# A change to a kernel

A Trainium2 kernel in raw Bass. Each change is traced through the code before it is run; then its result is given, and at the end why.

## The inputs

From the reference program:

~~~python
D_MODEL = 1024
BATCH = 1
SEQ = 1024
DEPTH = 1
DEC_BATCH = 1
DEC_SEQ = 256
PAST_LEN = 128
N_ATT_HEADS = 4
ATT_HEAD_DIM = 64
ATT_V_DIM = 2 * ATT_HEAD_DIM
ROT_DIM = ATT_HEAD_DIM // 4
ROPE_THETA = 500000.0
Q_BLOCK = 128
ATT_QK_W = N_ATT_HEADS * 2 * ATT_HEAD_DIM
ATT_V_W = N_ATT_HEADS * ATT_V_DIM
HY_WIDTH = 512
FILTER_EMB = 33
FILTER_HIDDEN = 64
DECAY_TARGET = 1e-2
FAST_DECAY_PCT = 0.3
SLOW_DECAY_PCT = 1.5
N_BRANCH = 2
IN_W = 2 * ATT_QK_W + ATT_V_W + 3 * HY_WIDTH + N_BRANCH * D_MODEL
N_MEM = 256
X_HEADS = 4
X_HEAD_DIM = D_MODEL // X_HEADS
N_EXPERTS = 16
EC_CAPACITY_FACTOR = 2
EXPERT_FF = 1024
EPS = 1e-6
kernel_name = "hybrid_diffattn_hyena_ec_encoder"
F32 = jnp.float32
~~~

The reference program's inputs, by name, type and shape:

~~~text
x_prompt: float32 [1, 1024, 1024]
x_sample: float32 [1, 256, 1024]
mem_prompt: float32 [1, 256, 1024]
mem_sample: float32 [1, 256, 1024]
norm_mix: float32 [1, 1024]
w_in: float32 [1, 1024, 5120]
lambda_q1: float32 [1, 64]
lambda_k1: float32 [1, 64]
lambda_q2: float32 [1, 64]
lambda_k2: float32 [1, 64]
subln: float32 [1, 128]
w_br_attn: float32 [1, 512, 1024]
hy_conv_w: float32 [1, 3, 1536]
hy_conv_b: float32 [1, 1536]
filt_w1: float32 [1, 33, 64]
filt_b1: float32 [1, 64]
filt_w2: float32 [1, 64, 64]
filt_b2: float32 [1, 64]
filt_w3: float32 [1, 64, 1024]
filt_freq: float32 [1, 64]
filt_bias: float32 [1, 512]
w_br_hyena: float32 [1, 512, 1024]
w_out: float32 [1, 1024, 1024]
norm_x: float32 [1, 1024]
norm_mem: float32 [1, 1024]
w_xq: float32 [1, 1024, 1024]
w_xkv: float32 [1, 1024, 2048]
w_xo: float32 [1, 1024, 1024]
norm_ffn: float32 [1, 1024]
w_router: float32 [1, 1024, 16]
w_exp_gate: float32 [1, 16, 1024, 1024]
w_exp_up: float32 [1, 16, 1024, 1024]
w_exp_down: float32 [1, 16, 1024, 1024]
norm_final: float32 [1024]
~~~

## The kernel

This version passes the check below. Parts that the changes do not touch are left out, as marked.

~~~python
from contextlib import ExitStack
import numpy as np
import concourse.bass as bass
from concourse import mybir
F32 = mybir.dt.float32
U32 = mybir.dt.uint32
BF16 = mybir.dt.bfloat16
ACT = mybir.ActivationFunctionType
ALU = mybir.AluOpType
AX = mybir.AxisListType
P = 128
D = 1024
KD = D // P
LP, LS = 1024, 256
T = LP + LS
NTP, NTS = LP // P, LS // P
NT = NTP + NTS
CHUNKS = [(0, 512), (512, 512), (1024, 256)]
HEADS, DH, DV = 4, 64, 128
# ... lines 20 to 25 left out
NMEM = 256
XH, XD = 4, 256
NE, FF = 16, 1024
CP, CS = 2 * LP // NE, 2 * LS // NE
CE = CP + CS
# ... lines 31 to 37 left out
V_MIX, V_X, V_MEM, V_FFN = 0, 8, 16, 24
V_CW, V_CB, V_FB, V_SUB, V_FREQ, V_B1, V_B2 = 32, 68, 80, 84, 85, 86, 87
NV = 88
def shape_tables():
# ... lines 42 to 58 left out
    def transforms(n):
        k = 2 * np.arange(n // 2) + 1
        even, odd = np.arange(0, n, 2), np.arange(1, n, 2)
        return np.stack([
            g(np.pi * ((t[:, None] * k[None, :]) % (4 * n)) / (2 * n))
            for g, t in ((np.cos, even), (np.cos, odd), (np.sin, even), (np.sin, odd))
        ])
    def rows(m):
        kinds, n, w = m.shape
        return np.ascontiguousarray(m.reshape(kinds, n // P, P, w).transpose(2, 0, 1, 3).astype(f))
    tp, ts = transforms(LP), transforms(LS)
    back = [0, 2, 1, 3]
    inv = ROT // 2
    freq = (f(500000.0) ** (-np.arange(0, ROT, 2).astype(f) / f(ROT))).astype(f)
    ang = (np.arange(LP).astype(f)[None, :] * freq[:, None]).astype(f)
    cos, sin = np.ones((P, LP), f), np.zeros((P, LP), f)
    perm = np.zeros((P, P), f)
    for c in range(2):
        a = DH * c
        cos[a:a + inv], cos[a + inv:a + ROT] = np.cos(ang), np.cos(ang)
        sin[a:a + inv], sin[a + inv:a + ROT] = np.sin(ang), np.sin(ang)
        for d in range(inv):
            perm[a + inv + d, a + d] = -1.0
            perm[a + d, a + inv + d] = 1.0
    return {
# ... lines 84 to 90 stand in the diff
        self.eng, self.sem, self.base, self.n = eng, sem, 0, 0
    def inc(self, ins):
        ins.then_inc(self.sem, 1)
        self.n += 1
    def value(self):
        return self.base + self.n
    def wait(self):
        self.eng.wait_ge(self.sem, self.base + self.n)
    def enter(self, i, per):
        self.start, self.per = self.base + self.n, per
        self.base, self.n = i * per + (self.start - per), 0
# ... lines 102 to 108 stand in the diff
inv_mm  inv_used hz_ready wv_in v_mm v_ready lam_in  lam_sum lam_exp lam_ready
wq_in wk_in rope_in qk_mm raw_qk pm_mm  q_roped k_roped k_zero
s_mm  smax_ready exp_ready  w_ready w_tr wt_ready pv_mm o_ready
 sub_sum sub_root sub_ready sub_tr at_ready
mg_in_0 mg_in_1 mg_mm mg_sig  m_ready wo_in xr_in wo_mm x1_ready
# ... lines 114 to 120 stand in the diff
    def rows_of(p, s, t, n):
        return (p if t < n else s)[(t % n) * P:(t % n + 1) * P, :]
    x_rows = [rows_of(a["x_prompt"][0], a["x_sample"][0], t, NTP) for t in range(NT)]
    out_rows = [rows_of(out_p[0], out_s[0], t, NTP) for t in range(NT)]
    mem_rows = [rows_of(a["mem_prompt"][0], a["mem_sample"][0], t, 2) for t in range(4)]
    w_in = a["w_in"][0]
    acc = nc.dram_tensor("residual_rows", [T, D], F32, kind="Internal").ap()
    hn = nc.dram_tensor("normed_rows", [T, D], F32, kind="Internal").ap()
    acc_quarters = acc.rearrange("t (j n) -> (t j) n", j=4)
    with ExitStack() as ctx:
        sem = {n: ctx.enter_context(nc.semaphore(n)) for n in SEMS}
        arena = ctx.enter_context(nc.sbuf_tensor("arena", [P, 204 * 256], F32))
        PS = ctx.enter_context(nc.psum_tensor("banks", [P, 8, 512], F32))
        def at(kb, *dims):
            n = int(np.prod(dims))
            v = arena[:, int(kb * 256):int(kb * 256) + n]
            if len(dims) == 2:
                v = v.rearrange("p (a b) -> p a b", a=dims[0])
            if len(dims) == 3:
                v = v.rearrange("p (a b c) -> p a b c", a=dims[0], b=dims[1])
            return v
        def small(name, shape, dt=F32):
            return ctx.enter_context(nc.sbuf_tensor(name, shape, dt))
        vec, ident, perm = small("vec", [P, NV]), small("ident_sb", [P, P]), small("perm_sb", [P, P])
# ... lines 145 to 150 left out
        rw = small("rw", [P, KD, NE])
        idx_p, idx_s, idx_q = small("idx_p", [P, NE], U32), small("idx_s", [CS, NE], U32), small("idx_q", [P, NE], U32)
        gates = small("gates", [P, 2, NE])
        now_p, now_s = small("now_p", [P, 1], U32), small("now_s", [CS, 1], U32)
# ... lines 155 to 164 left out
        HACC, HAB = at(186, 2, HY), at(192, 4, HY).rearrange("p (r s) c -> p r s c", r=2)
        XS = [at(182 + 4 * i, D) for i in range(3)]
        XN = [at(194 + 4 * i, D) for i in range(2)]
# ... lines 168 to 175 left out
        V, AO, AT = at(80, NT, HY), at(60, NT, HY), at(100, HEADS, T)
        WV, COS, SIN = at(120, KD, HY), at(136, LP), at(140, LP)
        PP = [[at(120 + 8 * i + 4 * c, LP) for c in range(2)] for i in range(2)]
        WT = [at(144 + 4 * i, KD, P) for i in range(2)]
        WQ, WK = at(160, KD, P), at(164, KD, P)
        QKRAW, RT = [at(168, T), at(173, T)], at(178, T)
        QK = [[at(100 + 5 * i, T) for i in range(3)], [at(184 + 5 * i, T) for i in range(3)]]
        LAMV = at(152, 4, DH)
        SQ = at(120, NT, HY)
        MT = at(60, KD, T)
# ... lines 186 to 189 left out
        X = at(0, NT, D)
        MEMT, MS = at(40, KD, 2 * NMEM), [at(56, D), at(116, D)]
        U2T = at(136, KD, T)
        XQW, XKW = [at(100 + 8 * b, KD, P) for b in range(2)], [at(104 + 8 * b, KD, P) for b in range(2)]
        QX, KX = at(60, KD, T), at(120, KD, 2 * NMEM)
        WXV, VM = [at(176, KD, 512), at(136, KD, 512)], at(100, 4, D)
        XP, PT = [at(176 + 4 * i, XH, NMEM) for i in range(2)], [at(184 + 4 * i, 2 * XH, P) for i in range(2)]
# ... lines 197 to 206 stand in the diff
        SL = at(122, 2, CE)
        YP, YS = at(124, D), at(128, 256)
        GROW = at(130, D)
        FIN = [at(4 * t, D) for t in range(NT)]
        def blocked(dram, c0, n):
            return dram[:, bass.ds(c0, n)].rearrange("(k p) c -> p k c", p=P)
        def bank4(b):
            return PS[:, b, :].rearrange("p (a c) -> p a c", a=4)
        def wide(v, n):
            return v.unsqueeze(2).to_broadcast([v.shape[0], v.shape[1], n])
# ... lines 217 to 224 left out
        N_MEM, N_X, N_FFN = NT, NT + 4, 2 * NT + 4
        NORMED = N_FFN + NT
        tiles = [slice(t * P, (t + 1) * P) for t in range(NT)]
        def keys(i):
            return (0, LP) if i < NTP else (LP, LS)
        def w_blocks(i):
            return (2 * i if i < NTP else 2 * NTP + (i - NTP)), (2 if i < NTP else 1)
        W_HEAD = 2 * NTP + NTS
        SUB_BANKS = (2, 3, 6, 7)
        UNITS = HEADS * NT
        XORDER = list(range(NTP, NT)) + list(range(NTP))
# ... lines 236 to 241 stand in the diff
            before, groups = w_blocks(u % NT)
            return W_HEAD * (u // NT) + before, groups
        RAW_JOBS = [[(0, 0)], [(1, 0)], [(0, 1)], [(1, 1)], [(0, 2), (1, 2)]]
# ... lines 245 to 252 left out
        def _(sp):
            sp.wait_ge(sem["vec_zero"], 1)
            n_vec = 0
            for row, v, r in ((V_MIX, a["norm_mix"], 8), (V_X, a["norm_x"], 8), (V_MEM, a["norm_mem"], 8),
                              (V_FFN, a["norm_ffn"], 8), (V_CB, a["hy_conv_b"], 12), (V_FB, a["filt_bias"], 4),
                              (V_SUB, a["subln"], 1)):
                sp.dma_start(VROW[row:row + r, :], v[0].rearrange("(r c) -> r c", c=P)).then_inc(sem["vec_in"], 16)
            sp.dma_start(VROW[V_CW:V_CW + 36, :], a["hy_conv_w"][0].rearrange("k (r c) -> (k r) c", c=P)).then_inc(sem["vec_in"], 16)
            for row, v in ((V_FREQ, a["filt_freq"]), (V_B1, a["filt_b1"]), (V_B2, a["filt_b2"])):
                sp.dma_start(VROW[row:row + 1, 0:FH], v).then_inc(sem["vec_in"], 16)
            sp.dma_start(ident[:, :], a["ident"]).then_inc(sem["const_in"], 16)
            sp.dma_start(perm[:, :], a["perm"]).then_inc(sem["const_in"], 16)
            sp.dma_start(FEAT[0:EMB, :], a["feat"]).then_inc(sem["feat_in"], 16)
            sp.dma_start(W1F[0:EMB, 0:FH], a["filt_w1"][0]).then_inc(sem["feat_in"], 16)
            sp.dma_start(W2F[0:FH, 0:FH], a["filt_w2"][0]).then_inc(sem["feat_in"], 16)
            sp.dma_start(W3F[0:FH, :], a["filt_w3"][0]).then_inc(sem["feat_in"], 16)
            sp.dma_start(DEC, a["decay"]).then_inc(sem["decay_in"], 16)
            sp.dma_start(FWD, a["fwd_p"]).then_inc(sem["fwd_in"], 16)
            sp.dma_start(FWDS, a["fwd_s"].rearrange("p a b c -> p (a b) c")).then_inc(sem["fwd_in"], 16)
            sp.dma_start(rw[:, :, :], blocked(a["w_router"][0], 0, NE)).then_inc(sem["wr_in"], 16)
# ... lines 273 to 284 left out
            sp.dma_start(INV, a["inv_p"]).then_inc(sem["inv_in"], 16)
            sp.dma_start(INVS, a["inv_s"].rearrange("p a b c -> p (a b) c")).then_inc(sem["inv_in"], 16)
            sp.wait_ge(sem["dft_mm"], 40)
            for g in range(HG):
                if g == 2:
                    sp.dma_start(WV, blocked(w_in, COL_V, HY)).then_inc(sem["wv_in"], 16)
                    sp.dma_start(COS, a["rope_cos"]).then_inc(sem["rope_in"], 16)
                    sp.dma_start(SIN, a["rope_sin"]).then_inc(sem["rope_in"], 16)
# ... lines 293 to 296 left out
            for h in range(HEADS):
# ... lines 298 to 306 left out
                sp.dma_start(wa, blocked(a["w_br_attn"][0], B * P, P)).then_inc(s, 16)
                sp.dma_start(wh, blocked(a["w_br_hyena"][0], B * P, P)).then_inc(s, 16)
            sp.wait_ge(sem["q_roped"], 3 * HEADS)
# ... lines 310 to 315 stand in the diff
            sp.dma_start(WO[0], blocked(a["w_out"][0], 0, 512)).then_inc(sem["wo_in"], 16)
            with sp.Fori(1, KD // 2) as c:
                for b in range(2):
# ... lines 319 to 323 left out
            sp.dma_start(X[:, 0:NTP, :], a["x_prompt"][0].rearrange("(t p) d -> p t d", p=P)).then_inc(sem["xr_in"], 16)
            sp.dma_start(X[:, NTP:NT, :], a["x_sample"][0].rearrange("(t p) d -> p t d", p=P)).then_inc(sem["xr_in"], 16)
# ... lines 326 to 357 left out
            for t in range(NT):
                sp.wait_ge(sem["x2_ready"], X2_AT[t])
                s = "acc_out" if t < NTP else "acc_out_s"
                sp.dma_start(acc[tiles[t], :], X[:, t, :]).then_inc(sem[s], 16)
                sp.wait_ge(sem["xn_ready"], N_FFN + t + 1)
                sp.dma_start(hn[tiles[t], :], XN[t % 2]).then_inc(sem[f"hn_out_{t % 2}"], 16)
# ... lines 364 to 366 left out
            sp.wait_ge(sem["acc_out_s"], 16 * NTS)
            sp.wait_ge(sem["xo2_mm"], 2 * NT)
            sp.wait_ge(sem["rt_mm"], NT)
            expert_halves(0, True, (2, 3, 4, 5))
            sp.dma_start(GROW, a["norm_final"].unsqueeze(0).to_broadcast([P, D])).then_inc(sem["gain_in"], 16)
            with sp.Fori(1, NE) as e:
                expert_halves(e, False, range(6))
            sp.wait_ge(sem["gu_mm"], 8 * NE)
            sp.wait_ge(sem["scatter_p"], 16 * NE)
            sp.wait_ge(sem["scatter_s"], 16 * NE)
# ... lines 377 to 383 left out
        def _(pool):
            taps = Count(pool, sem["h_pool"])
            for r in range(NT):
                pool.wait_ge(sem["h_dve"], taps_at(r)[1])
                taps.inc(pool.tensor_tensor(SF[:, r, :], TAP[:, r % 2, 0, :], TAP[:, r % 2, 1, :], ALU.add))
                taps.inc(pool.tensor_tensor(DF[:, r, :], TAP[:, r % 2, 0, :], TAP[:, r % 2, 1, :], ALU.subtract))
            pool.wait_ge(sem["dft_mm"], 40)
            for n, v in enumerate(("lambda_q1", "lambda_k1", "lambda_q2", "lambda_k2")):
                pool.dma_start(LAMV[:, n, :], a[v].to_broadcast([P, DH])).then_inc(sem["lam_in"], 16)
            def gather(e, first):
                if not first:
                    pool.wait_ge(sem["gather_p"], e * 16)
                    pool.wait_ge(sem["gather_s"], e * 16)
                pool.tensor_copy(now_p[:, :], idx_p[:, bass.ds(e, 1)]).then_inc(sem["col_ready"], 1)
                pool.tensor_copy(now_s[:, :], idx_s[:, bass.ds(e, 1)]).then_inc(sem["col_ready"], 1)
                if not first:
                    pool.wait_ge(sem["xe_tr"], e * 3)
                pool.wait_ge(sem["col_ready"], e * 2 + 2)
                pool.tensor_tensor(turn[:, :], ones[:, 0:1], ones[:, 0:1], ALU.mult)
                pool.indirect_dma_start(XE, None, hn, bass.IndirectOffsetOnAxis(ap=now_p[:, 0:1], axis=0)).then_inc(sem["gather_p"], 16)
                pool.indirect_dma_start(XES, None, hn, bass.IndirectOffsetOnAxis(ap=now_s[:, 0:1], axis=0)).then_inc(sem["gather_s"], 16)
            def scatter(e, first):
                if not first:
                    pool.wait_ge(sem["scatter_p"], e * 16)
                    pool.wait_ge(sem["scatter_s"], e * 16)
                pool.tensor_copy(out_p_idx[:, :], idx_p[:, bass.ds(e, 1)]).then_inc(sem["scol_ready"], 1)
                pool.tensor_copy(out_q_idx[:, :], idx_q[:, bass.ds(e, 1)]).then_inc(sem["scol_ready"], 1)
                pool.wait_ge(sem["scol_ready"], e * 2 + 2)
                pool.wait_ge(sem["y_out"], e * 3 + 3)
                pool.tensor_tensor(turn[:, :], ones[:, 0:1], ones[:, 0:1], ALU.mult)
                pool.indirect_dma_start(acc, bass.IndirectOffsetOnAxis(ap=out_p_idx[:, 0:1], axis=0), YP, None,
# ... lines 415 to 421 stand in the diff
            pool.wait_ge(sem["acc_out_s"], 16 * NTS)
            gather(0, True)
            gather(1, False)
            scatter(0, True)
            with pool.Fori(1, NE - 1) as e:
                gather(e + 1, False)
                scatter(e, False)
            scatter(NE - 1, False)
        @block.tensor
        def _(pe):
            def product(out, pairs):
                for n, (l, r) in enumerate(pairs):
                    last = pe.matmul(out, l, r, start=(n == 0), stop=(n == len(pairs) - 1))
                return last
            def wait(name, v):
                pe.wait_ge(sem[name], v)
            wait("vec_in", 16 * 11)
            wait("const_in", 32)
            pe.transpose(PS[:, 0, 0:NV], VROW[0:NV, :], ident[0:NV, 0:NV]).then_inc(sem["vec_tr"], 1)
            wait("feat_in", 64)
            wait("vec_ready", 1)
            for layer, (w, h) in enumerate(((W1F, FEAT), (W2F, H1))):
                if layer:
                    wait("sin_ready", 1)
                for n, (c0, cn) in enumerate(CHUNKS):
                    product(PS[:, n, 0:cn], [(w, h[:, c0:c0 + cn])]).then_inc(sem["mlp_mm"], 1)
            wait("sin_ready", 2)
            for r in range(NT):
# ... lines 450 to 453 left out
                product(PS[:, b + 1, :], [(H2[:, tiles[r]], W3F[:, HY:2 * HY])]).then_inc(sem["h_mm"], 1)
            wait("sums_ready", 1)
            for s in range(2):
                for g in range(HG):
                    last = product(PS[:, 0, 4 * s + g:4 * s + g + 1], [(HACC[:, s, tiles[g]], ones[:, 0:1])])
            last.then_inc(sem["norm_mm"], 1)
            def dft(q, even, odd):
# ... lines 461 to 464 left out
                for kind in (0, 2, 1, 3):
# ... lines 466 to 470 left out
                    product(PS[:, b + kind, :], pairs).then_inc(sem["dft_mm"], 1)
            wait("h_pool", 2 * NT)
            wait("fwd_in", 32)
# ... lines 474 to 476 left out
            def turn_rows(q):
                wait("xn_ready", q + 1)
                for half in range(2):
                    if q >= 1:
                        wait("ut_ready", 2 * (q - 1) + half + 1)
                    for k in range(4):
                        last = pe.transpose(PS[:, 6 + half, k * P:(k + 1) * P], XN[q % 2][:, tiles[4 * half + k]], ident[:, :])
                    last.then_inc(sem["xn_tr"], 1)
# ... lines 485 to 492 left out
            def turn_z(g):
                wait("z_ready", g + 1)
                for part, (n0, n1) in enumerate(((0, 4), (4, 8), (8, 10))):
# ... lines 496 to 499 left out
                    for r in range(n0, n1):
                        base, odd = (256 * (r % 4), r // 4) if r < NTP else (LP, r - NTP)
                        last = pe.transpose(PS[:, 6 + part % 2, (r - n0) * P:(r - n0 + 1) * P],
# ... lines 503 to 519 left out
            for g in range(HG):
# ... lines 521 to 532 left out
                for odd in range(2):
                    last = product(PS[:, 5, odd * P:(odd + 1) * P],
                                   [(KS[:, 4, 2 * odd + s, tiles[g]], INVS[:, 2 * odd + s, :]) for s in range(2)])
                last.then_inc(sem["inv_mm"], 1)
            def project_job(h, j):
# ... lines 538 to 549 left out
                for n, (part, chunk) in enumerate(RAW_JOBS[j]):
                    c0, cn = CHUNKS[chunk]
                    last = product(PS[:, job_bank(h, j), n * cn:(n + 1) * cn],
                                   [((WQ, WK)[part][:, k, :], UT[:, k, c0:c0 + cn]) for k in range(KD)])
                last.then_inc(sem["qk_mm"], 1)
            def turn_job(h, j):
# ... lines 556 to 559 left out
                for n, (part, chunk) in enumerate(TURN_JOBS[j]):
                    c0, cn = CHUNKS[chunk]
                    last = product(PS[:, job_bank(h, j), n * cn:(n + 1) * cn], [(perm[:, :], QKRAW[part][:, c0:c0 + cn])])
                last.then_inc(sem["pm_mm"], 1)
            def scores(u):
# ... lines 565 to 571 left out
                for c, kk in enumerate(both):
                    if u >= 1:
                        wait("exp_ready", 2 * (u - 1) + c + 1)
                    for n in range(0, kn, 512):
                        m = min(512, kn - n)
                        last = product(PS[:, 2 * c + n // 512, 0:m], [(q[:, tiles[i]], kk[:, k0 + n:k0 + n + m])])
                    last.then_inc(sem["s_mm"], 1)
            def turn_map(u):
                before, groups = turned(u)
                wait("w_ready", u + 1)
                for g in range(groups):
                    if u >= 1:
                        wait("wt_ready", turned(u - 1)[0] + min(g + 1, turned(u - 1)[1]))
                    for m in range(4 * g, min(4 * g + 4, keys(u % NT)[1] // P)):
                        last = pe.transpose(PS[:, 4 + g, (m % 4) * P:(m % 4 + 1) * P], PP[u % 2][0][:, tiles[m]], ident[:, :])
# ... lines 587 to 630 left out
            for q in range(3 * HEADS):
# ... lines 632 to 634 left out
                for t in range(4 * n, min(4 * n + 4, NT)):
                    last = pe.transpose(PS[:, SUB_BANKS[q % 4], (t % 4) * P:(t % 4 + 1) * P], AO[:, t, tiles[h]], ident[:, :])
# ... lines 637 to 669 left out
            def cross_project(B, b, first):
# ... lines 671 to 684 left out
                product(PS[:, 4 * b + 3, :], [(XKW[b][:, k, :], MEMT[:, k, :]) for k in range(KD)]).then_inc(sem["xb_mm"], 1)
# ... lines 686 to 692 left out
            for q in range(8):
# ... lines 694 to 697 left out
                product(PS[:, q % 4, :], [(MEMT[:, k, tiles[m]], WXV[n][:, k, :]) for k in range(KD)]).then_inc(sem["vm_mm"], 1)
            def cross_scores(i):
# ... lines 700 to 703 left out
                for hx in range(XH):
                    last = product(PS[:, 2 * (i % 2) + hx // 2, (hx % 2) * NMEM:(hx % 2 + 1) * NMEM],
                                   [(QX[:, 2 * hx + j, tiles[t]], KX[:, 2 * hx + j, m0:m0 + NMEM]) for j in range(2)])
                last.then_inc(sem["xs_mm"], 1)
            def cross_turn(i):
                wait("xp_ready", i + 1)
                for half in range(2):
                    if i >= 1:
                        wait("pt_ready", 2 * (i - 1) + half + 1)
                    for o in range(4 * half, 4 * half + 4):
                        last = pe.transpose(PS[:, 4 + half, (o % 4) * P:(o % 4 + 1) * P],
                                            XP[i % 2][:, o // 2, (o % 2) * P:(o % 2 + 1) * P], ident[:, :])
                    last.then_inc(sem["xp_tr"], 1)
            def cross_values(i):
                m0 = 0 if XORDER[i] < NTP else 2
                wait("pt_ready", 2 * i + 2)
                for half in range(2):
                    if i >= 1:
                        wait("ot_ready", 2 * (i - 1) + half + 1)
                    for o in range(4 * half, 4 * half + 4):
                        hx = o // 2
                        last = product(PS[:, 6 + half, (o % 4) * P:(o % 4 + 1) * P],
                                       [(VM[:, m0 + j, tiles[o]], PT[i % 2][:, 2 * hx + j, :]) for j in range(2)])
                    last.then_inc(sem["xo_mm"], 1)
            def cross_project_out(q):
# ... lines 729 to 731 left out
                if q >= 4:
                    wait("x2_ready", q - 3 if q < XO_PROMPT + 2 else q - 1)
                product(PS[:, xo_bank(q), :], [(OT[:, k, tiles[t]], WXO[n][:, k, :]) for k in range(KD)]).then_inc(sem["xo2_mm"], 1)
# ... lines 735 to 744 left out
                    cross_project_out(0)
                cross_turn(i)
            cross_project_out(1)
# ... lines 748 to 759 stand in the diff
                if q in X2_AT:
                    turn_rows(N_FFN + X2_AT.index(q))
                if q - 1 in X2_AT:
                    route(X2_AT.index(q - 1))
# ... lines 764 to 770 stand in the diff
                    turn_rows(N_FFN + NTP)
# ... lines 772 to 785 stand in the diff
                if not first:
                    wait("xet_ready", e * 3)
                for half in range(2):
                    for k in range(4 * half, 4 * half + 4):
                        last = pe.transpose(PS[:, 3 + half, (k % 4) * P:(k % 4 + 1) * P], XE[:, tiles[k]], ident[:, :])
                    last.then_inc(sem["xe_tr"], 1)
                for k in range(KD):
                    last = pe.transpose(PS[:, 5, k * CS:(k + 1) * CS], XES[:, tiles[k]], ident[0:CS, 0:CS])
                last.then_inc(sem["xe_tr"], 1)
            def gate_up(e, first):
                wait("xet_ready", e * 3 + 3)
                for f in range(FF // P):
# ... lines 798 to 800 left out
                    if not (first and f < 3):
                        wait("he_ready", e * 8 + (f - 2))
                    for part, w in enumerate((WG, WU)):
                        last = product(PS[:, f % 3, part * CE:(part + 1) * CE],
                                       [(w[f // 4][:, k, tiles[f % 4]], XET[:, k, :]) for k in range(KD)])
                    last.then_inc(sem["gu_mm"], 1)
            def down(e, first, last_one):
# ... lines 808 to 810 left out
                for n in range(2):
                    wait(f"ed{n}", e * 16 + 16)
                    product(PS[:, 6 + n, :], [(HE[:, f, 0:CP], WD[n][:, f, :]) for f in range(FF // P)]).then_inc(sem["dn_mm"], 1)
                if not last_one:
                    wait("xet_ready", e * 3 + 6)
                for f in range(FF // P):
                    for j in range(4):
                        last = pe.matmul(PS[CS * j:CS * (j + 1), 5, 0:256], HE[:, f, CP:CE],
                                         WD[j // 2][:, f, (j % 2) * 256:(j % 2 + 1) * 256],
                                         start=(f == 0), stop=(f == FF // P - 1), tile_position=(0, CS * j))
                last.then_inc(sem["dn_mm"], 1)
# ... lines 822 to 833 left out
        def _(act):
# ... lines 835 to 837 left out
            for r in range(NT):
                act.wait_ge(sem["h_dve"], taps_at(r)[1])
                if r >= 2:
                    act.wait_ge(sem["dve_step"], 14 + taps_summed(r - 2))
# ... lines 842 to 862 left out
            def raw_out(b, raw, first_bank):
                for n, off in enumerate((1, 513, LP + 3)):
                    cn = CHUNKS[n][1]
                    act.wait_ge(sem["hy_mm"], 3 * b + n + 1)
                    last = act.copy(raw[:, off:off + cn], PS[:, first_bank + n, 0:cn])
# ... lines 868 to 888 left out
            def raw_out_job(h, j):
# ... lines 890 to 893 left out
                for n, (part, chunk) in enumerate(RAW_JOBS[j]):
                    c0, cn = CHUNKS[chunk]
                    last = act.copy(QKRAW[part][:, c0:c0 + cn], PS[:, job_bank(h, j), n * cn:(n + 1) * cn])
# ... lines 897 to 999 left out
        def _(dve):
# ... lines 1001 to 1003 left out
            dve.memset(eps[:, :], EPS).then_inc(sem["vec_zero"], 1)
            dve.wait_ge(sem["vec_tr"], 1)
            dve.tensor_copy(vec[:, :], PS[:, 0, 0:NV]).then_inc(sem["vec_ready"], 1)
            dve.wait_ge(sem["vec_ready"], 1)
            c = step = Count(dve, sem["dve_step"])
# ... lines 1009 to 1025 left out
            dve.wait_ge(sem["decay_in"], 16)
            for r in range(NT):
# ... lines 1028 to 1039 left out
                into = HACC[:, r // NTP, :]
# ... lines 1041 to 1070 left out
            def scaled(q, src, stored):
                dve.wait_ge(sem["norm_act"], 2 * q + 2)
                col = slice(q % 16, q % 16 + 1)
                dve.reciprocal(stat[:, 2, col], stat[:, 1, col]).then_inc(sem["root_rec"], 1)
                if q >= 2:
                    dve.wait_ge(sem["xn_tr"], 2 * (q - 1))
                if stored and q >= N_FFN + 2:
                    dve.wait_ge(sem[f"hn_out_{q % 2}"], 16 * ((q - N_FFN) // 2))
                dve.wait_ge(sem["root_rec"], q + 1)
                dve.tensor_scalar(XN[q % 2], src, stat[:, 2, col], None, ALU.mult).then_inc(sem["xn_ready"], 1)
            def rows_in(q, dst, t, gain):
                for half in range(2):
                    dve.wait_ge(sem["xn_tr"], 2 * q + half + 1)
                    g = vec[:, gain + 4 * half:gain + 4 * half + 4]
                    dve.tensor_tensor(dst[:, 4 * half:4 * half + 4, tiles[t]], bank4(6 + half), wide(g, P), ALU.mult).then_inc(sem["ut_ready"], 1)
# ... lines 1086 to 1170 left out
                dve.wait_ge(sem["pm_mm"], 5 * h + j + 1)
# ... lines 1172 to 1242 left out
            def merged(B, b):
                for n, (c0, cn) in enumerate(CHUNKS):
# ... lines 1245 to 1249 left out
                    dve.tensor_tensor(MT[:, bass.ds(B, 1), c0:c0 + cn].rearrange("p a n -> p (a n)"), TM[:, s, 0, 0:cn], TM[:, s, 1, 0:cn],
                                      ALU.add).then_inc(sem["m_ready"], 1)
# ... lines 1252 to 1260 left out
            for q in range(2 * NT):
# ... lines 1262 to 1264 left out
                dve.tensor_tensor(dst, PS[:, q % 6, :], dst, ALU.add).then_inc(sem["x1_ready"], 1)
# ... lines 1266 to 1268 left out
            def keys_out(B, b):
                dve.wait_ge(sem["xb_mm"], B * 4 + 4)
                dve.tensor_copy(KX[:, bass.ds(B, 1), :].rearrange("p a n -> p (a n)"), PS[:, 4 * b + 3, :]).then_inc(sem["xk_ready"], 1)
# ... lines 1272 to 1281 left out
            def cross_out(i):
                for half in range(2):
                    dve.wait_ge(sem["xo_mm"], 2 * i + half + 1)
                    dve.tensor_copy(OT[:, 4 * half:4 * half + 4, tiles[XORDER[i]]], bank4(6 + half)).then_inc(sem["ot_ready"], 1)
            for i in range(NT):
# ... lines 1287 to 1291 left out
                xmax.inc(dve.tensor_reduce(r[:, 0, :], s, AX.X, ALU.max))
                xmax.wait()
                dve.tensor_scalar(r[:, 1, :], r[:, 0, :], -(XD ** -0.5), None, ALU.mult).then_inc(sem["xmax_ready"], 1)
# ... lines 1295 to 1297 left out
                dve.tensor_tensor(XP[i % 2], XP[i % 2], wide(r[:, 3, :], NMEM), ALU.mult).then_inc(sem["xp_ready"], 1)
# ... lines 1299 to 1302 left out
            def second_residual(q):
                t, n = XO_JOBS[q]
                dve.wait_ge(sem["xo2_mm"], q + 1)
                dst = X[:, t, n * 512:(n + 1) * 512]
                dve.tensor_tensor(dst, PS[:, xo_bank(q), :], dst, ALU.add).then_inc(sem["x2_ready"], 1)
            def normed_tile(t):
# ... lines 1309 to 1315 stand in the diff
                c.inc(dve.tensor_reduce(RM[:, 0, t0:t0 + n], logits, AX.X, ALU.max))
                c.wait()
                dve.tensor_tensor(lg, logits, wide(RM[:, 0, t0:t0 + n], NE), ALU.subtract).then_inc(sem["rt_low"], 1)
                dve.wait_ge(sem["rt_exp"], turn_no)
                c.inc(dve.tensor_reduce(RM[:, 1, t0:t0 + n], lg, AX.X, ALU.add))
                c.wait()
                c.inc(dve.reciprocal(RM[:, 0, t0:t0 + n], RM[:, 1, t0:t0 + n]))
# ... lines 1323 to 1337 stand in the diff
            for q in range(XO_PROMPT):
# ... lines 1339 to 1375 stand in the diff
                for half in range(2):
                    g = vec[:, V_FFN + 4 * half:V_FFN + 4 * half + 4]
                    dve.tensor_tensor(XET[:, 4 * half:4 * half + 4, 0:CP], bank4(3 + half), wide(g, P), ALU.mult).then_inc(sem["xet_ready"], 1)
                dve.tensor_tensor(XET[:, :, CP:CE], PS[:, 5, 0:KD * CS].rearrange("p (k s) -> p k s", k=KD),
                                  wide(vec[:, V_FFN:V_FFN + KD], CS), ALU.mult).then_inc(sem["xet_ready"], 1)
            def hidden(e):
                for f in range(FF // P):
                    dve.wait_ge(sem["silu_ready"], e * 8 + (f + 1))
                    dve.tensor_tensor(HE[:, f, :], SL[:, f % 2, :], PS[:, f % 3, CE:2 * CE], ALU.mult).then_inc(sem["he_ready"], 1)
            def results(e, first):
                if not first:
                    dve.wait_ge(sem["scatter_p"], e * 16)
                    dve.wait_ge(sem["scatter_s"], e * 16)
                for n in range(2):
                    dve.wait_ge(sem["dn_mm"], e * 3 + (n + 1))
                    dve.tensor_scalar(YP[:, n * 512:(n + 1) * 512], PS[:, 6 + n, :], gates[:, 0, bass.ds(e, 1)], None,
                                      ALU.mult).then_inc(sem["y_out"], 1)
                dve.wait_ge(sem["dn_mm"], e * 3 + 3)
                dve.tensor_scalar(YS, PS[:, 5, 0:256], gates[:, 1, bass.ds(e, 1)], None, ALU.mult).then_inc(sem["y_out"], 1)
# ... lines 1395 to 1405 left out
            for t in range(NT):
# ... lines 1407 to 1409 left out
                dve.scalar_tensor_tensor(FIN[t], FIN[t], stat[:, 2, t:t + 1], GROW, ALU.mult, ALU.mult).then_inc(sem["fin_ready"], 1)
# ... lines 1411 to 1427 left out
~~~

## The check

Each version is built for the chip and then run in the instruction-level simulator with its race detector on. The run must end, and the outputs must be finite and agree with the reference within bounds. A version can fail by a data race, a semaphore race, a deadlock, NaN or inf, wrong values, a read of memory that it has not written, or a refusal by the build. The simulator fills memory that was never written with NaN and refuses most reads of bytes that still belong to an earlier tile.

## Change 1, to the kernel above

~~~diff
--- before.py
+++ after.py
@@ -84,7 +84,7 @@
         "feat": feat, "decay": decay,
         "fwd_p": rows(tp), "fwd_s": rows(ts),
         "inv_p": rows(tp.transpose(0, 2, 1)[back] / LP), "inv_s": rows(ts.transpose(0, 2, 1)[back] / LS),
-        "rope_cos": cos, "rope_sin": sin, "perm": perm, "ident": np.eye(P, dtype=f),
+        "rope_cos": cos, "rope_sin": sin, "perm": perm, "ident": np.eye(P, dtype=f), "reverse": np.eye(P, dtype=f)[::-1],
     }
 class Count:
     def __init__(self, eng, sem):
@@ -102,7 +102,7 @@
     def leave(self, passes):
         assert self.n == self.per, (self.n, self.per)
         self.base, self.n = 0, self.start + passes * self.per
-SEMS = """dve_step vec_zero vec_in vec_tr vec_ready const_in feat_in decay_in fwd_in inv_in
+SEMS = """dve_step vec_zero vec_in vec_tr vec_ready const_in rev_in feat_in decay_in fwd_in inv_in
 mlp_mm  arg_ready sin_ready h_mm h_dve tap_abs sums_ready h_pool norm_mm invn_ready
 dft_mm dft_act dft_dve x_in_0 x_in_1 x_in_2 norm_act root_rec xn_ready xn_tr ut_ready
 hy_in_0 hy_in_1 hy_in_2 hy_mm raw_ready pad_zero  conv_done z_ready z_tr zt_ready
@@ -114,7 +114,7 @@
 mem_in_0 mem_in_1 wxv_in_0 wxv_in_1 vm_mm vm_ready xb_in_0 xb_in_1 xb_mm q_ready xk_ready
 xs_mm  xmax_ready xexp_ready  xp_ready xp_tr pt_ready xo_mm ot_ready
 wx_in_0 wx_in_1 xo2_mm x2_ready acc_out acc_out_s hn_out_0 hn_out_1 wr_in rt_mm  rt_low rt_exp aff_ready aff_tr
- slots_ready idx_tr idx_ready eg0 eu0 eg1 eu1 ed0 ed1 col_ready gather_p gather_s xe_tr xet_ready
+ slots_ready slots_tr sorted_ready reversed idx_tr idx_ready eg0 eu0 eg1 eu1 ed0 ed1 col_ready gather_p gather_s xe_tr xet_ready
 gu_mm silu_ready he_ready scol_ready dn_mm y_out scatter_p scatter_s gain_in
 fin_act fin_rec fin_ready fin_out""".split() + [f"fin_in_{t}" for t in range(NT // 2)]
 def encoder_kernel(nc, a, out_p, out_s):
@@ -197,10 +197,14 @@
         OT = at(136, KD, T)
         WXO = [at(40, KD, 512), at(120, KD, 512)]
         HT = at(60, KD, T)
-        LG, AF = at(176, NT, NE), at(177, T)[0:NE]
-        VAL, IDX = at(182, CE)[0:NE], at(183, CE)[0:NE].bitcast(U32)
-        SLOT_I, SLOT_V = at(184, P + CS + P)[0:NE], at(186, P + CS + P)[0:NE]
+        LG, AFP, AFS = at(176, NT, NE), at(177, LP // 2)[0:2 * NE], at(179, LS)[0:NE]
+        VALP, IDXP = at(180, CP)[0:2 * NE], at(180.5, CP)[0:2 * NE].bitcast(U32)
+        VALS, IDXS = at(181, CS)[0:NE], at(181.25, CS)[0:NE].bitcast(U32)
+        SLOT_P = at(182, CP)[0:2 * NE]
+        SLOT_I, SLOT_V = at(184, CS + P)[0:NE], at(186, CS + P)[0:NE]
         RM = at(188, 2, 16)
+        SORTED = at(189, 2, 2 * NE)
+        FIRST = at(190, 3, NE)
         WG, WU, WD = [at(0, KD, 512), at(32, KD, 512)], [at(16, KD, 512), at(48, KD, 512)], [at(64, KD, 512), at(80, KD, 512)]
         XE, XES = at(100, D), at(104, D)[0:CS]
         XET, HE = at(112, KD, CE), at(117, KD, CE)
@@ -236,6 +240,8 @@
         XO_JOBS = [(t, n) for n in range(2) for t in range(4)] + [(t, n) for t in range(4, NT) for n in range(2)]
         X2_AT = [XO_JOBS.index((t, 1)) + 1 for t in range(NT)]
         XO_PROMPT = 2 * NTP
+        def logit_slot(t):
+            return 2 * (t % 4) + t // 4 if t < NTP else t
         def xo_bank(q):
             return q % 4 if q < XO_PROMPT else q % 2
         def turned(u):
@@ -310,6 +316,8 @@
             sp.wait_ge(sem["k_roped"], 6 * HEADS)
             merge_load(0, 0)
             merge_load(1, 1)
+            sp.wait_ge(sem["pm_mm"], 5 * HEADS)
+            sp.dma_start(perm[:, :], a["reverse"]).then_inc(sem["rev_in"], 16)
             sp.wait_ge(sem["s_mm"], 2 * UNITS)
             sp.dma_start(WO[1], blocked(a["w_out"][0], 512, 512)).then_inc(sem["wo_in"], 16)
             sp.wait_ge(sem["sub_ready"], 1)
@@ -415,7 +423,7 @@
                                         compute_op=ALU.add).then_inc(sem["scatter_p"], 16)
                 pool.indirect_dma_start(acc_quarters, bass.IndirectOffsetOnAxis(ap=out_q_idx[:, 0:1], axis=0), YS, None,
                                         compute_op=ALU.add).then_inc(sem["scatter_s"], 16)
-            pool.wait_ge(sem["idx_ready"], 5)
+            pool.wait_ge(sem["idx_ready"], 4)
             pool.wait_ge(sem["hn_out_0"], 16 * NT // 2)
             pool.wait_ge(sem["hn_out_1"], 16 * NT // 2)
             pool.wait_ge(sem["acc_out"], 16 * NTP)
@@ -748,12 +756,8 @@
             cross_values(NT - 1)
             def route(t):
                 wait("ut_ready", 2 * (N_FFN + t) + 2)
-                product(PS[:, 4, t * NE:(t + 1) * NE], [(HT[:, k, tiles[t]], rw[:, k, :]) for k in range(KD)]).then_inc(sem["rt_mm"], 1)
-            def turn_affinities(t0, n, bank):
-                for t in range(t0, t0 + n):
-                    m = t - t0
-                    last = pe.transpose(PS[0:NE, bank + m // 4, (m % 4) * P:(m % 4 + 1) * P], LG[:, t, :], ident[:, :])
-                last.then_inc(sem["aff_tr"], 1)
+                s = logit_slot(t)
+                product(PS[:, 4, s * NE:(s + 1) * NE], [(HT[:, k, tiles[t]], rw[:, k, :]) for k in range(KD)]).then_inc(sem["rt_mm"], 1)
             wait("wr_in", 16)
             for q in range(2, XO_PROMPT):
                 cross_project_out(q)
@@ -764,7 +768,10 @@
             turn_rows(N_FFN + NTP - 1)
             route(NTP - 1)
             wait("aff_ready", 1)
-            turn_affinities(0, NTP, 2)
+            for m in range(NTP // 2):
+                last = pe.transpose(PS[0:2 * NE, 2, m * P:(m + 1) * P],
+                                    LG[:, 2 * m:2 * m + 2, :].rearrange("p h e -> p (h e)"), ident[:, :])
+            last.then_inc(sem["aff_tr"], 1)
             for q in range(XO_PROMPT, 2 * NT):
                 cross_project_out(q)
                 if q == X2_AT[NTP]:
@@ -772,14 +779,20 @@
             route(NTP)
             turn_rows(N_FFN + NT - 1)
             route(NT - 1)
+            wait("slots_ready", 1)
+            pe.transpose(PS[:, 3, 0:2 * NE], SLOT_P, ident[0:2 * NE, 0:2 * NE])
+            pe.transpose(PS[:, 3, 2 * NE:4 * NE], VALP, ident[0:2 * NE, 0:2 * NE]).then_inc(sem["slots_tr"], 1)
             wait("aff_ready", 2)
-            turn_affinities(NTP, NTS, 5)
-            wait("slots_ready", 1)
-            pe.transpose(PS[:, 4, 0:NE], SLOT_I[:, 0:P], ident[0:NE, 0:NE])
-            pe.transpose(PS[0:CS, 4, NE:2 * NE], SLOT_I[:, P:P + CS], ident[0:NE, 0:NE])
-            pe.transpose(PS[:, 4, 2 * NE:3 * NE], SLOT_I[:, P + CS:2 * P + CS], ident[0:NE, 0:NE])
-            pe.transpose(PS[:, 4, 3 * NE:4 * NE], SLOT_V[:, 0:P], ident[0:NE, 0:NE])
-            pe.transpose(PS[:, 4, 4 * NE:5 * NE], SLOT_V[:, P + CS:2 * P + CS], ident[0:NE, 0:NE]).then_inc(sem["idx_tr"], 1)
+            for m in range(NTS):
+                last = pe.transpose(PS[0:NE, 5, m * P:(m + 1) * P], LG[:, NTP + m, :], ident[:, :])
+            last.then_inc(sem["aff_tr"], 1)
+            wait("rev_in", 16)
+            wait("sorted_ready", 1)
+            product(PS[:, 2, 0:4 * NE], [(perm[:, :], SORTED.rearrange("p k h -> p (k h)"))]).then_inc(sem["reversed"], 1)
+            wait("slots_ready", 2)
+            pe.transpose(PS[0:CS, 4, 0:NE], SLOT_I[:, 0:CS], ident[0:NE, 0:NE])
+            pe.transpose(PS[:, 4, NE:2 * NE], SLOT_I[:, CS:CS + P], ident[0:NE, 0:NE])
+            pe.transpose(PS[:, 4, 2 * NE:3 * NE], SLOT_V[:, CS:CS + P], ident[0:NE, 0:NE]).then_inc(sem["idx_tr"], 1)
             def turn_slots(e, first):
                 wait("gather_p", e * 16 + 16)
                 wait("gather_s", e * 16 + 16)
@@ -1309,7 +1322,7 @@
                 scaled(N_FFN + t, X[:, t, :], True)
                 rows_in(N_FFN + t, HT, t, V_FFN)
             c = step
-            def affinities(turn_no, t0, n, bank):
+            def affinities(turn_no, t0, n, bank, into):
                 dve.wait_ge(sem["rt_mm"], t0 + n)
                 logits = PS[:, 4, t0 * NE:(t0 + n) * NE].rearrange("p (t e) -> p t e", e=NE)
                 lg = LG[:, t0:t0 + n, :]
@@ -1323,15 +1336,13 @@
                 c.wait()
                 dve.tensor_tensor(lg, lg, wide(RM[:, 0, t0:t0 + n], NE), ALU.mult).then_inc(sem["aff_ready"], 1)
                 dve.wait_ge(sem["aff_tr"], turn_no)
-                for m in range(0, n, 4):
-                    w = P * min(4, n - m)
-                    c.inc(dve.tensor_copy(AF[:, (t0 + m) * P:(t0 + m) * P + w], PS[0:NE, bank + m // 4, 0:w]))
-            def largest(tok, s0, r, rounds):
+                c.inc(dve.tensor_copy(into, PS[0:into.shape[0], bank, 0:into.shape[1]]))
+            def largest(tok, val, idx, r, rounds):
+                v = val[:, 8 * r:8 * r + 8]
                 c.wait()
-                v = VAL[:, s0 + 8 * r:s0 + 8 * r + 8]
                 c.inc(dve.max(v, tok))
                 c.wait()
-                c.inc(dve.max_index(IDX[:, s0 + 8 * r:s0 + 8 * r + 8], v, tok))
+                c.inc(dve.max_index(idx[:, 8 * r:8 * r + 8], v, tok))
                 if r + 1 < rounds:
                     c.wait()
                     c.inc(dve.match_replace(tok, v, tok, -1.0))
@@ -1339,37 +1350,50 @@
                 second_residual(q)
                 if q + 1 in X2_AT:
                     normed_tile(X2_AT.index(q + 1))
-            affinities(1, 0, NTP, 2)
-            between = {2: lambda: second_residual(XO_PROMPT), 5: lambda: second_residual(XO_PROMPT + 1),
-                       6: lambda: scaled(N_FFN + NTP, X[:, NTP, :], True), 8: lambda: second_residual(XO_PROMPT + 2),
-                       9: lambda: rows_in(N_FFN + NTP, HT, NTP, V_FFN), 10: lambda: second_residual(XO_PROMPT + 3),
-                       11: lambda: scaled(N_FFN + NTP + 1, X[:, NTP + 1, :], True),
-                       12: lambda: rows_in(N_FFN + NTP + 1, HT, NTP + 1, V_FFN)}
+            affinities(1, 0, NTP, 2, AFP)
+            between = {3: lambda: second_residual(XO_PROMPT), 7: lambda: second_residual(XO_PROMPT + 1),
+                       8: lambda: scaled(N_FFN + NTP, X[:, NTP, :], True), 11: lambda: second_residual(XO_PROMPT + 2),
+                       12: lambda: rows_in(N_FFN + NTP, HT, NTP, V_FFN), 15: lambda: second_residual(XO_PROMPT + 3)}
             for r in range(CP // 8):
-                largest(AF[:, 0:LP], 0, r, CP // 8)
+                largest(AFP, VALP, IDXP, r, CP // 8)
                 if r in between:
                     between[r]()
-            affinities(2, NTP, NTS, 5)
+            c.wait()
+            dve.tensor_copy(SLOT_P, IDXP).then_inc(sem["slots_ready"], 1)
+            scaled(N_FFN + NTP + 1, X[:, NTP + 1, :], True)
+            rows_in(N_FFN + NTP + 1, HT, NTP + 1, V_FFN)
+            dve.wait_ge(sem["slots_tr"], 1)
+            dve.tensor_copy(SORTED.rearrange("p k h -> p (k h)"), PS[:, 3, 0:4 * NE]).then_inc(sem["sorted_ready"], 1)
+            affinities(2, NTP, NTS, 5, AFS)
+            dve.wait_ge(sem["reversed"], 1)
+            dve.wait_ge(sem["sorted_ready"], 1)
+            back = PS[:, 2, 0:4 * NE].rearrange("p (k h) -> p k h", k=2)
+            c.inc(dve.tensor_tensor(FIRST[:, 0, :], SORTED[:, 1, 0:NE], back[:, 1, NE:2 * NE], ALU.is_ge))
+            c.inc(dve.tensor_scalar(FIRST[:, 1, :], back[:, 0, NE:2 * NE], float(LP // 2), None, ALU.add))
+            dve.tensor_tensor(gates[:, 0, :], SORTED[:, 1, 0:NE], back[:, 1, NE:2 * NE], ALU.max).then_inc(sem["idx_ready"], 1)
+            c.wait()
+            c.inc(dve.tensor_tensor(FIRST[:, 2, :], SORTED[:, 0, 0:NE], FIRST[:, 1, :], ALU.subtract))
+            c.wait()
+            c.inc(dve.tensor_tensor(FIRST[:, 2, :], FIRST[:, 2, :], FIRST[:, 0, :], ALU.mult))
+            c.wait()
+            dve.tensor_tensor(idx_p[:, :], FIRST[:, 2, :], FIRST[:, 1, :], ALU.add).then_inc(sem["idx_ready"], 1)
             for r in range(CS // 8):
-                largest(AF[:, LP:T], CP, r, CS // 8)
+                largest(AFS, VALS, IDXS, r, CS // 8)
             c.wait()
-            c.inc(dve.tensor_copy(SLOT_I[:, 0:CE], IDX))
+            c.inc(dve.tensor_copy(SLOT_I[:, 0:CS], IDXS))
             c.wait()
-            c.inc(dve.tensor_scalar(SLOT_I[:, CP:CE], SLOT_I[:, CP:CE], float(LP), None, ALU.add))
-            c.inc(dve.tensor_copy(SLOT_V[:, 0:CP], VAL[:, 0:CP]))
+            c.inc(dve.tensor_scalar(SLOT_I[:, 0:CS], SLOT_I[:, 0:CS], float(LP), None, ALU.add))
             c.wait()
             for j in range(4):
-                o = CE + CS * j
-                c.inc(dve.tensor_scalar(SLOT_I[:, o:o + CS], SLOT_I[:, CP:CE], 4.0, float(j), ALU.mult, ALU.add))
-                c.inc(dve.tensor_copy(SLOT_V[:, o:o + CS], VAL[:, CP:CE]))
+                o = CS * (j + 1)
+                c.inc(dve.tensor_scalar(SLOT_I[:, o:o + CS], SLOT_I[:, 0:CS], 4.0, float(j), ALU.mult, ALU.add))
+                c.inc(dve.tensor_copy(SLOT_V[:, o:o + CS], VALS))
             c.wait()
             dve.memset(RM[:, :, :], 0.0).then_inc(sem["slots_ready"], 1)
             dve.wait_ge(sem["idx_tr"], 1)
-            dve.tensor_copy(idx_p[:, :], PS[:, 4, 0:NE]).then_inc(sem["idx_ready"], 1)
-            dve.tensor_copy(idx_s[:, :], PS[0:CS, 4, NE:2 * NE]).then_inc(sem["idx_ready"], 1)
-            dve.tensor_copy(idx_q[:, :], PS[:, 4, 2 * NE:3 * NE]).then_inc(sem["idx_ready"], 1)
-            for s in range(2):
-                dve.tensor_copy(gates[:, s, :], PS[:, 4, (3 + s) * NE:(4 + s) * NE]).then_inc(sem["idx_ready"], 1)
+            dve.tensor_copy(idx_s[:, :], PS[0:CS, 4, 0:NE]).then_inc(sem["idx_ready"], 1)
+            dve.tensor_copy(idx_q[:, :], PS[:, 4, NE:2 * NE]).then_inc(sem["idx_ready"], 1)
+            dve.tensor_copy(gates[:, 1, :], PS[:, 4, 2 * NE:3 * NE]).then_inc(sem["idx_ready"], 1)
             dve.wait_ge(sem["idx_ready"], 5)
             def slots_in(e):
                 dve.wait_ge(sem["xe_tr"], e * 3 + 3)
~~~

### Trace

1. Hunks in order.
- A `reverse` table, 128x128, is added.
- New semaphores: `rev_in`, `slots_tr`, `sorted_ready`, `reversed`.
- Arena views: AFP, AFS, VALP, IDXP, VALS, IDXS, SLOT_P, SORTED and FIRST in KB 177 to 191. SLOT_I and SLOT_V shrink to 160 columns.
- `logit_slot` permutes prompt logits in bank 4.
- SP reloads `perm` with `reverse` after `pm_mm` 20.
- Pool waits for `idx_ready` 4 instead of 5.
- PE: prompt affinities turn into bank 2 on 32 partitions. SLOT_P and VALP turn into bank 3, sample affinities into bank 5, a reversing product goes to bank 2, and three transposes go to bank 4.
- DVE: two half-length selections run together and are then merged. `idx_ready` receives its five increments in a new order.

2. Is the token mapping right? `2 * (t % 4) + t // 4` gives t=0 slot 0, t=4 slot 1, t=1 slot 2, t=7 slot 7. `LG[:, 2*m:2*m+2, :]` holds tiles m and m+4, so partition 16h+e, column 128m+p is token 512h+128m+p. The added `float(LP // 2)` = 512 matches half 1. Tiles 8 and 9 keep slots 8 and 9.

3. Is the merge right? Each half gives 128 descending values. After the transposes, SORTED is [128, 2, 32], with indices at k=0 and values at k=1. The reversal gives B[127-i]. The elementwise maximum of A[i] and B[127-i] is the top 128 of the union. `FIRST[:,2] = (A - B) * (A>=B)` plus B selects the matching index. Indices up to 1023 are exact in fp32. Order within the slots does not matter, because the gates and the indices use the same choice.

4. Operand legality. `is_ge` and `max` each take one SBUF and one PSUM input; the Trainium skill's page on PSUM allows at most one tensor input from PSUM, so these hold. All PSUM outputs are fp32. Transposes take [32,128] against `ident[0:32, 0:32]`, which fits.

5. Is `perm` overwritten while still read? SP waits for `pm_mm` at 5*4 = 20, and the last `turn_job` raises it to 20. PE later does `wait("rev_in", 16)` before the product. That closes both sides.

6. Arena. AFP takes 177-179, AFS 179-180, VALP 180-180.5, IDXP 180.5-181, VALS 181-181.125, IDXS 181.25-181.375, SLOT_P 182-182.5, SLOT_I 184-184.625, SLOT_V 186-186.625, RM 188, SORTED 189-189.25, FIRST 190-190.1875. These are disjoint. XP and PT were there before; their last reads precede `cross_project_out`, whose results DVE consumed before selection. SLOT_V columns 32:160 are written by the j loop and only those are transposed. SLOT_I 0:32 is written as well.

7. Can the engines block each other? PE at q=18 waits for `x2_ready` 17 (DVE r=3) and then turns tile 8, which needs `scaled` at r=8. DVE at r=11 needs `xo2_mm` 19, raised before that turn. q=19 needs `x2_ready` 18, given at r=7. `route(8)` needs `rows_in` at r=12, and r=15 needs `xo2_mm` 20, already issued. DVE then raises `slots_ready` 1, scales tile 9, and PE turns and routes it. PE passes `slots_ready` 1 and raises `slots_tr`. DVE raises `sorted_ready` and then `aff_ready` 2. PE raises `aff_tr` 2 and `reversed`. DVE finishes the sample and raises `slots_ready` 2, then PE raises `idx_tr`. No cycle appears in the printed lines; the ACT side is left out.

8. DVE hazards inside the merge. FIRST[:,0] and FIRST[:,1] are counted, and `c.wait()` precedes each dependent read. The last `max_index` and `max` are awaited before SLOT_P. PE reads of VALP follow `slots_ready`. SORTED is awaited through `sorted_ready`.

9. PSUM reuse in banks 2, 3 and 5. The bank 2 product follows `sorted_ready`, itself after the AFP copy. Bank 3 was last read by `second_residual(15)`, before `slots_ready`. DVE's read of bank 3 ends before `sorted_ready`, which PE awaited, so `turn_slots(0)` may write bank 3. The bank 5 copy into AFS is awaited by `c.wait()` in `largest` before `slots_ready` 2.

10. Does anything order bank 4 reuse? The increments of `idx_ready` are: `gates[:, 0, :]` = 1, `idx_p` = 2, `idx_s` = 3 (reads bank 4), `idx_q` = 4 (reads bank 4), and `gates[:, 1, :]` from `PS[:, 4, 2 * NE:3 * NE]` = 5. Pool now does `pool.wait_ge(sem["idx_ready"], 4)`. That suffices for the three index tables, given one DVE queue in order.

It says nothing about completion of the fifth read. Pool then waits for hn_out, acc_out and acc_out_s, all stores of the FFN rows and residual that do not depend on that read, and its own `col_ready`. It starts the gathers.

PE's `turn_slots(0, True)` waits only for `gather_p` 16 and `gather_s` 16. The `xet_ready` wait is under `if not first`. It transposes half 0 into bank 3 and half 1 into `PS[:, 4, 0:512]`. Columns 32:48 are the very bytes of the gates read.

11. Could another edge close it? PE's last wait on DVE before this is `slots_ready` 2, which precedes `idx_tr` and so precedes the read. DVE's `wait_ge(sem["idx_ready"], 5)` orders only DVE. Lines 822 to 833 left out hold the PE calls; no wait on `idx_ready` is printed for PE. Before the change Pool's wait for 5 carried all the bank 4 reads through the gathers to PE. Now a DVE read and a PE write of bank 4 have no path between them. The gather's roughly 2 µs makes bad data unlikely in time, but time is not an order.

12. Other readers. `results(0)` reads the gates after DVE's own wait for 5. `scatter` needs `idx_q`, covered by 4. Bank 2 is rewritten by `gate_up` after `xet_ready` 3, later than the merge reads.

13. Weighing. Arithmetic, layout and progress hold. The lowered Pool threshold leaves the last bank 4 read unordered with the first expert's transpose, on every schedule. The forecast is a data race reported on PSUM bank 4; the remaining doubt is an unprinted PE wait.

Verdict before the run: it fails with a data race (chance of passing: 13 in 100).

### Result

The version failed with a data race.

~~~text
PsumBankConflict: PSUM bank conflict (core 0): PE WRITE(banks) and the earlier DVE READ(banks) both use PSUM bank 4, partitions 0-31, and nothing orders them: the earlier instruction is DVE instruction #1140 and engine PE is only synchronized with DVE instructions through #1139.
Prior Instruction I-8763 : DVE TensorCopy out=[dt.float32@gates_set+16:[[32, 128], [1, 16]]] in=[dt.float32@banks_set+2080:[[4096, 128], [1, 16]]]  update:S[idx_ready]++1
Current Instruction I-4413 :  PE Matmult out=[dt.float32@banks_set+2048:[[4096, 128], [1, 128]]] in=[dt.float32@ident_sb_set:[[128, 128], [1, 128]], dt.float32@arena_set+26112:[[52224, 128], [1, 128]]] start_tensor_calc=True stop_tensor_calc=True is_transpose=True tile_size=(128, 128) tile_position=(0, 0) 
~~~

## Trying a fix

Step 10 found it. DVE #1140 is the fifth `idx_ready` increment, the copy into `gates[:, 1, :]` from `PS[:, 4, 2 * NE:3 * NE]`; PE is synchronized only through #1139, the `idx_q` copy. Pool must again wait for 5, so that the gathers carry the read's completion to PE.

~~~diff
--- before.py
+++ after.py
@@ -424,5 +424,5 @@
                 pool.indirect_dma_start(acc_quarters, bass.IndirectOffsetOnAxis(ap=out_q_idx[:, 0:1], axis=0), YS, None,
                                         compute_op=ALU.add).then_inc(sem["scatter_s"], 16)
-            pool.wait_ge(sem["idx_ready"], 4)
+            pool.wait_ge(sem["idx_ready"], 5)
             pool.wait_ge(sem["hn_out_0"], 16 * NT // 2)
             pool.wait_ge(sem["hn_out_1"], 16 * NT // 2)
~~~

The five increments are `gates[:, 0, :]`, `idx_p`, `idx_s`, `idx_q` and `gates[:, 1, :]`, so 5 is reached and DVE's own wait for 5 already needs it. PE gets the last read through `gather_p` and `gather_s` before it writes bank 4. No new cycle arises, since DVE needs nothing of Pool before the fifth copy. The remaining risk is a later fault hidden by this one, such as a value error in the merge. Chance of passing: 88 in 100.

The patched version passed the check.

The run confirms that the restored wait clears the reported fault and that none shows behind it; the patched version was not run on a chip. It is a cure. It gives up the start of the gathers ahead of the last gates copy. `wait("idx_ready", 5)` in `turn_slots`, with Pool left at 4, is another place, untested. "DVE needs nothing of Pool" is false: `wait("h_pool", 2 * NT)` leads to DVE, but those increments come before Pool's wait.

## Why change 1 failed

Engines are ordered only by semaphores, and PSUM is guarded by bank and quadrant: the rule comes from the Trainium skill's PSUM page. Before the change, Pool's threshold covered all five bank 4 copies, and the gathers passed that on to PE. On a chip an overlap would raise `PSUM_COLLISION` and could spoil the gates. The roughly 2 µs gather between makes an overlap unlikely, and no run shows one.

The trace in hindsight. The forecast before the first run was right. Steps 10 and 11 decided it, and they hold. The result settles the doubt about an unprinted PE wait, and the patched version's pass agrees with step 13 that arithmetic, layout and progress hold.

Step 6 is false in "their last reads precede `cross_project_out`". The printed PE order has `cross_project_out(1)` ahead of `cross_values(NT - 1)`, which still reads PT. Only the products from q=2 on follow it. The space is still free, because DVE consumes products through q=15 before the selection. Step 7 leaves the ACT side open, as it says.

To carry over. When a change lowers a semaphore threshold because the consumer's own data is ready earlier, list every access, in SBUF or PSUM, whose completion the dropped increments reported. Check that each later access on another engine that conflicts with one of them still has an ordered path from it. In PSUM any access by another engine to the same bank and quadrant conflicts, whichever bytes it touches.
